# A change to a kernel

A Trainium2 kernel in raw Bass. Each change is traced through the code before it is run; then its result is given, and at the end why.

## The inputs

From the reference program:

~~~python
D_MODEL = 1024
BATCH = 1
SEQ = 512
DEPTH = 2
GRID_W = 64
CTX_LEN = 256
HEAD_DIM = 64
NA_HEADS = 4
NA_WIN_R = 8
NA_WIN_C = 16
NA_QCB = 16
NA_BAND = 32
FNET_GROUPS = 4
FNET_GROUP_DIM = 64
SWA_HEADS = 4
SWA_KV_HEADS = 2
SWA_WINDOW = 128
SWA_BLOCK = 128
HGRN_HEADS = 4
HGRN_DK = 64
HGRN_DV = 64
HGRN_CHUNK = 64
ROPE_THETA = 10000.0
EPS = 1e-6
W_A = NA_HEADS * HEAD_DIM
W_B = FNET_GROUPS * FNET_GROUP_DIM
W_C = SWA_HEADS * HEAD_DIM
W_C_KV = SWA_KV_HEADS * HEAD_DIM
W_DK = HGRN_HEADS * HGRN_DK
W_DV = HGRN_HEADS * HGRN_DV
D_MIX = W_A + W_B + W_C + W_DV
IN_SPLITS = (W_A, W_A, W_A, W_B, W_C, W_C_KV, W_C_KV, W_DK, W_DK, W_DK, W_DV, W_DV)
D_IN = sum(IN_SPLITS)
D_FF = -(-8 * D_MODEL // (3 * 256)) * 256
kernel_name = "hybrid_natten_fnet_swa_hgrn2_dit"
F32 = jnp.float32
_drawn_inputs = setup_inputs
def setup_inputs(seed: int = 0) -> dict:
    key = jax.random.key(seed)
    ks = jax.random.split(key, 20)
    nrm = lambda k, shape, s: jax.random.normal(k, shape, F32) * s
    return {
        'x': nrm(ks[0], (BATCH, SEQ, D_MODEL), 1.0),
        'c': nrm(ks[1], (BATCH, D_MODEL), 1.0),
        'ctx': nrm(ks[2], (BATCH, CTX_LEN, D_MODEL), 1.0),
        'c_ctx': nrm(ks[3], (D_MODEL,), 1.0),
        'w_ada': nrm(ks[4], (DEPTH, D_MODEL, 6 * D_MODEL), 0.5 * D_MODEL ** -0.5),
        'b_ada': nrm(ks[5], (DEPTH, 6 * D_MODEL), 0.02),
        'g_pre_mix': 1.0 + nrm(ks[6], (DEPTH, D_MODEL), 0.1),
        'g_post_mix': 1.0 + nrm(ks[7], (DEPTH, D_MODEL), 0.1),
        'g_pre_ffn': 1.0 + nrm(ks[8], (DEPTH, D_MODEL), 0.1),
        'g_post_ffn': 1.0 + nrm(ks[9], (DEPTH, D_MODEL), 0.1),
        'w_in': nrm(ks[10], (DEPTH, D_MODEL, D_IN), D_MODEL ** -0.5),
        'w_out': nrm(ks[11], (DEPTH, D_MIX, D_MODEL), D_MIX ** -0.5),
        'na_rpb': nrm(ks[12], (DEPTH, NA_HEADS, 2 * NA_WIN_R - 1, 2 * NA_WIN_C - 1), 0.2),
        'w_fnet': nrm(ks[13], (DEPTH, W_B, W_B), W_B ** -0.5),
        'swa_sink': nrm(ks[14], (DEPTH, SWA_HEADS), 1.0),
        'hgrn_lb_logits': nrm(ks[15], (2, DEPTH, W_DK), 1.0),
        'hgrn_norm_g': 1.0 + nrm(ks[16], (DEPTH, W_DV), 0.1),
        'w_ffn_in': nrm(ks[17], (DEPTH, D_MODEL, 2 * D_FF), D_MODEL ** -0.5),
        'w_ffn_out': nrm(ks[18], (DEPTH, D_FF, D_MODEL), D_FF ** -0.5),
    }
def setup_inputs(seed=0):
    import zlib
    import numpy as np
    out = dict(_drawn_inputs(seed))
    spreads = {}
    factors = {'na_rpb': 8.0, 'swa_sink': 8.0, 'hgrn_lb_logits': 3.341}
    for name, (base, spread) in spreads.items():
        noise = np.random.default_rng([zlib.crc32(name.encode()), seed]).standard_normal(out[name].shape)
        drawn = base * np.exp(spread * noise) if base else spread * noise
        out[name] = __import__('jax').numpy.asarray(drawn.astype(out[name].dtype))
    for name, factor in factors.items():
        out[name] = (out[name] * factor).astype(out[name].dtype)
    return out
~~~

## The kernel

This version passes the check below. Parts that the changes do not touch are left out, as marked.

~~~python
from contextlib import ExitStack
import numpy as np
import concourse.bass as bass
from concourse import mybir
from concourse.alu_op_type import AluOpType as ALU
ACT = mybir.ActivationFunctionType
AX_X = mybir.AxisListType.X
F32 = mybir.dt.float32
F32R = mybir.dt.float32r
U8 = mybir.dt.uint8
P = 128
D = 1024
NC = D // P
LAT, CTX = 512, 256
TOK = LAT + CTX
# ... lines 16 to 23 left out
N_PROJ, N_PROJ_CTX = 22, 12
ADA_ORDER = tuple(range(12)) + tuple(range(16, 40)) + tuple(range(12, 16))
PROJ_ORDER = (tuple(range(FF, QA)) + tuple(range(QD, N_PROJ)) + tuple(range(FF)) + tuple(range(QS, QD))
              + tuple(range(QA, QS)))
N_ALONE = 8
PAIRS_ALONE, PAIRS_BETWEEN, QUARTERS_AT = 8, 4, 12
FFN_CHUNKS = (8, 8, 6)
RING = 3
N_OUT = NC
# ... lines 33 to 38 stand in the diff
BAND = 32
BAND0 = (0, 8, 24, 32)
LEVELS = 7
ROOT_TABLES = "natural_log_exp_and_others"
KEYS = 640
STREAMS = ((0, LAT, 0), (LAT, TOK, 1))
# ... lines 45 to 48 left out
def tile_counts(layer):
    g = layer * 49
    at = {"proj": g}
# ... lines 52 to 54 left out
    for p, kc in enumerate(FFN_CHUNKS):
# ... lines 56 to 65 left out
STEP_AT = (0, 7, 10, 14, 16, 19) + tuple(19 + 3 * n for n in range(1, 13)) + \
# ... lines 67 to 92 left out
def hybrid_kernel(nc, xT, cvec, wstream, adaT, badaT, gT, rpb, wf, sink, lbT, hgT, dftL, dftC, dftD, rotm,
                  rope, swamask, namask, lvmask, sqc, out):
    with ExitStack() as ctx:
        def sem(name):
            return ctx.enter_context(nc.semaphore(name))
# ... lines 98 to 102 left out
        def at(name, shape, dt, base, off=0):
            return nc.alloc_sbuf_tensor_at(name, shape, dt, offset=base + off)
        CH = TOK * 4
        r_x, r_h, r_big, r_f = region(NC * CH), region(2 * NC * CH), region(N_PROJ * CH), region(NC * CH)
        r_w, r_ada, r_cb = region(3 * 2 * D * 4), region(2 * D * 4), region(2 * D * 4)
# ... lines 108 to 110 left out
        h_hi = at("h_hi", [P, NC, TOK], F32R, r_h)
        h_lo = at("h_lo", [P, NC, TOK], F32R, r_h, NC * CH)
# ... lines 113 to 116 left out
        sq = at("sq", [P, 2, TOK], F32, r_big, 16 * CH)
        tmp = at("tmp", [P, 2, TOK], F32, r_big, 18 * CH)
        lnms = at("lnms", [P, TOK], F32, r_big, 20 * CH)
        rstd = at("rstd", [P, TOK], F32, r_big, 21 * CH)
        f_t = at("f_t", [P, NC, TOK], F32, r_f)
        raw = at("raw", [P, RING, D], F32, r_w)
        w_lo = at("w_lo", [P, RING, NC, P], F32R, r_w)
# ... lines 124 to 129 stand in the diff
            n = int(np.prod(shape[1:])) * (4 if dt == F32 else 1)
            small_top[0] += (n + 31) // 32 * 32
            assert small_top[0] <= 5700
            return at(name, shape, dt, r_sm, small_top[0] - (n + 31) // 32 * 32)
        consts = small("consts", [P, 3, P])
# ... lines 135 to 140 stand in the diff
        col_sc = small("col_sc", [P, NC, 2])
        col_gs = small("col_gs", [P, NC, 2])
        col_gg = small("col_gg", [P, NC, 2])
        eps_c = small("eps_c", [P, 1])
        sinks = small("sinks", [P, DEPTH, 4])
        sink8 = small("sink8", [P, DEPTH, 4])
        lbc = small("lbc", [P, 2, DEPTH, 2])
        lb = small("lb", [P, 2, 2])
        lb1 = small("lb1", [P, 2, 2])
        lbt = small("lbt", [P, 2, 2, 2])
        hgain = small("hgain", [P, DEPTH, 2])
        mx = small("mx", [P, 2, 2])
        nb = small("nb", [P, 3, 2])
        sums = small("sums", [P, 3, 2])
        rinv = small("rinv", [P, 3, 2])
        hmask = small("hmask", [P, LEVELS - 1, HD], U8)
        ident64 = small("ident64", [P, HD])
# ... lines 158 to 164 left out
        s_sb = at("s_sb", [P, 3, 2, 656], F32, r_h)
        pt_sb = at("pt_sb", [P, 2, 2 * KEYS], F32, r_h, 15744)
        na_b = at("na_b", [P, 9, 256], F32, u_at, FF * CH + 8704)
        na_v = at("na_v", [P, 2, 2, 256], F32, r_f, 2 * CH + 2048)
# ... lines 169 to 180 left out
        hk_l = pair("hk", lambda l: [P, 2, TOK], lambda p: (r_x, 2 * p * CH), lambda p: (r_f, 2 * p * CH))
        ha_l = pair("ha", lambda l: [P, 2, TOK], lambda p: (r_x, (4 + 2 * p) * CH), lambda p: (r_f, (4 + 2 * p) * CH))
        hq_l = pair("hq", lambda l: [P, 2, (TOK, LAT)[l]], lambda p: (r_f, 2 * p * CH), lambda p: (r_cb, 4096 * p))
        hs_l = pair("hs", lambda l: [P, (TOK, LAT)[l]], lambda p: (r_f, (6 + p) * CH), lambda p: (r_ada, 2048 * p))
        hd_l = pair("hd", lambda l: [P, 2, (TOK, LAT)[l] // 2], lambda p: (r_f, (4 + p) * CH),
                    lambda p: (r_ada, 4096 + 2048 * p))
        ho_l = pair("ho", lambda l: [P, (TOK, LAT)[l]], lambda p: (r_f, (4 + p) * CH), lambda p: (r_ada, 4096 + 2048 * p))
        hst_l = pair("hst", lambda l: [P, 2, 6, P], lambda p: ((r_f, 4 * CH), (u_at, QD * CH))[p],
                     lambda p: ((r_ada, 0), (u_at, QD * CH))[p])
        hkt_l = hk_l
        hms_l = [at(f"hms{l}", [P, TOK], F32, *((r_x, 4 * CH), (r_f, 4 * CH))[l]) for l in range(DEPTH)]
        hv = [at(f"hv{p}", [P, 6, P], F32, u_at, (IV + p) * CH) for p in range(2)]
        hatt = [at(f"hatt{p}", [P, 2, TOK], F32, u_at, (FF + 2 * p) * CH) for p in range(2)]
        ada_junk = at("ada_junk", [P, D], F32, u_at, UB * CH)
        hmask_f = at("hmask_f", [P, 2 * LEVELS, P], F32, r_f)
        psum = ctx.enter_context(nc.psum_tensor("psum", [P, 4096], F32))
        ps = [psum[:, 1024 * i:1024 * i + 1024] for i in range(4)]
# ... lines 198 to 200 left out
        raw_ld = [sem(f"raw_loaded{u}") for u in range(RING)]
        w_hi_done, w_lo_done = sem("w_hi_done"), sem("w_lo_done")
        blk_done = sem("block_product_done")
        bank_free = [sem(f"block_bank_free{u}") for u in range(2)]
        hid_hi_done, hid_lo_done = sem("hid_hi_done"), sem("hid_lo_done")
        ada_ld = [sem(f"ada_loaded{u}") for u in range(2)]
        ada_done, ada_copied = sem("ada_products_done"), sem("ada_copied")
# ... lines 208 to 213 stand in the diff
        sq_sum = sem("squares_summed")
        ada_0_ld = [sem(f"ada_first_loaded{k}") for k in range(ADA_FIRST)]
        ada_0_done = sem("ada_first_done")
        sq_ready, sq_used = sem("squares_ready"), sem("squares_used")
        rstd_ready = sem("rstd_ready")
        scaled = sem("scaled_ready")
        hhi_ready, hlo_ready = sem("h_hi_ready"), sem("h_lo_ready")
        x_upd, pn_m = sem("x_updated"), sem("post_norm_scaled")
        mix_done = sem("mixer_done")
        fn_ld, fn_a, fn_abe = sem("fnet_loaded"), sem("fnet_channels"), sem("fnet_channels_copied")
        fn_t, fn_te, fn_o = sem("fnet_tokens"), sem("fnet_tokens_folded"), sem("fnet_out")
        fn_s, fn_sc = sem("fnet_sine_sums"), sem("fnet_sine_sums_copied")
        at_ld, rope_ld = sem("swa_masks_loaded"), sem("rope_tables_loaded")
        na_ld = [sem(f"na_bias_loaded{u}") for u in range(2)]
        na_mask = sem("na_mask_loaded")
        na_bias, na_st = sem("na_bias_ready"), sem("na_block_staged")
        at_pre, at_pre_c = sem("attention_v_transposed"), sem("attention_v_copied")
        rope_p, rope_d = sem("rope_rotated"), sem("rope_done")
        at_s, at_m, at_n, at_p = sem("scores"), sem("score_max"), sem("score_max_negated"), sem("probs")
        at_r, at_k = sem("prob_sums_inverted"), sem("sink_column_restored")
        at_t, at_tc, at_pv = sem("probs_transposed"), sem("probs_t_copied"), sem("pv_done")
        at_q, at_o = sem("probs_scaled"), sem("attention_out_copied")
        nv_t, nv_c = sem("na_v_transposed"), sem("na_v_copied")
        hg_ld, hg_gate, hg_mc = sem("hgrn_masks_loaded"), sem("hgrn_gates"), sem("hgrn_masks_converted")
        hg_f = sem("hgrn_gates_bounded")
        def by_pair(name):
            return [sem(f"{name}{p}") for p in range(2)]
# ... lines 241 to 281 left out
        def facing(rows, m, blocks):
            step, n = rows.ap[1]
            return bass.AP(rows.tensor, rows.offset, [list(rows.ap[0]), [step + m, 2], [2 * m, blocks], [1, m]])
        def decay_across(l, p, i, off, blocks, back):
            a, rows = totals(l, p, i, off)
            m = 1 << i
            if back:
                return bass.AP(a.tensor, a.offset + rows + 1, [list(a.ap[0]), [-rows - 1, 2], [2, blocks], [0, m]])
            return bass.AP(a.tensor, a.offset + 1, [list(a.ap[0]), [rows - 1, 2], [2, blocks], [0, m]])
        LEVEL_AT = [0, 0] + [TOK - (TOK >> i) for i in range(1, LEVELS)]
        def tile_source(k):
            for l in range(DEPTH):
                b = k - 2 * TP[l]["proj"]
                if 0 <= b < N_PROJ:
                    return k - b + PROJ_ORDER[b]
            return k
        STEPS = [steps_after(l) for l in range(DEPTH)]
        def first_units(k):
            return ada_0[0][:, 2 * k:2 * k + 2] if k < 6 else ada_0[1][:, 2 * k - 12:2 * k - 10]
        @block.sync
        def _(sp):
# ... lines 303 to 314 stand in the diff
                    sp.dma_start(raw[:, k % RING], wstream[tile_source(k)]).then_inc(raw_ld[k % RING], 16)
            def bias_table(l, cb):
                if cb >= 2:
                    sp.wait_ge(na_bias, 4 * l + cb - 1)
                for rq in range(ROWS):
                    off = (l * 15 + 7 - rq) * 4 * RPB_W + BAND0[cb] - 16 * cb + RPB_PAD
                    src = bass.AP(rpb.tensor, off, [[1, 16], [RPB_W, 4 * ROWS], [1, BAND]])
                    dst = na_r[16 * rq:16 * rq + 16, cb % 2].rearrange("p (n c) -> p n c", c=BAND)
                    sp.dma_start(dst, src).then_inc(na_ld[cb % 2], 16)
            def attention_tables(l):
                sp.wait_ge(mix_done, MIXERS * l + 1)
                sp.dma_start(sw_r[:], rotm).then_inc(rope_ld, 16)
                sp.dma_start(sw_cs[:], rope).then_inc(rope_ld, 16)
# ... lines 328 to 334 stand in the diff
                first_out = 2 * TP[l]["wout"]
                stream(first, first_out)
                attention_tables(l)
                stream(first_out, first_out + RING)
                sp.wait_ge(blk_done, first_out)
                sp.dma_start(sw_m[:], swamask).then_inc(at_ld, 16)
                for cb in range(2, 4):
                    bias_table(l, cb)
                first = first_out + RING
            stream(first, N_TILES)
            outT = out.rearrange("(c p) t -> p c t", p=P)
            for c in range(0, NC, 2):
                sp.wait_ge(x_upd, 2 * DEPTH * NC - NC + c + 2)
                sp.dma_start(outT[:, c:c + 2], x[:, c:c + 2, 0:LAT]).then_inc(s_out, 16)
            sp.wait_ge(s_out, 16 * NC // 2)
        @block.gpsimd
        def _(pool):
            def ada_loads(p0, n):
                for q in range(p0, p0 + n):
                    for u in range(2):
                        pool.wait_ge(ada_done, 4 * q + (2 * u - 1))
                        pool.dma_start(ada_w[:, u], adaT[2 * ADA_ORDER[q] + (2 * ADA_FIRST + u)]).then_inc(ada_ld[u], 16)
# ... lines 357 to 361 left out
            def squares(g0, b0, n, T):
                for b in range(b0, min(b0 + n, N_OUT - 1)):
                    pool.wait_ge(bank_free[b % 2], g0 + b // 2 + 2)
                    f = f_t[:, b, 0:T]
                    link(pool.tensor_tensor(sq[:, 1 if b == 0 else 0, 0:T], f, f, ALU.mult))
                    if b:
                        link(pool.tensor_tensor(sq[:, 1, 0:T], sq[:, 1, 0:T], sq[:, 0, 0:T], ALU.add))
                    if b == N_OUT - 2:
                        pool.sem_inc(sq_sum, 1)
# ... lines 371 to 386 stand in the diff
                if l == 0:
                    ada_loads(1, PAIRS_ALONE + PAIRS_BETWEEN - 1)
                def stage(cb):
                    if cb >= 2:
                        pool.wait_ge(at_s, unit0["na", l] + 2 * (cb - 1))
# ... lines 392 to 411 left out
                if l == 0:
                    pool.wait_ge(mix_done, 2)
                    for k in range(2):
                        half = xT.rearrange("(k c p) t -> k p c t", k=2, p=P)[k]
                        pool.dma_start(x[:, NC // 2 * k:NC // 2 * (k + 1)], half).then_inc(x_back, 16)
# ... lines 417 to 425 left out
        def _(act):
# ... lines 427 to 431 left out
            def split_hi(k):
                if k < N_TILES:
                    act.wait_ge(raw_ld[k % RING], 16 * (k // RING + 1))
                    act.activation(w_hi[:, k % RING].rearrange("p c n -> p (c n)"), raw[:, k % RING], ACT.Copy)\
                       .then_inc(w_hi_done, 1)
# ... lines 437 to 443 left out
            def project(l, b):
# ... lines 445 to 447 left out
                act.activation(as_product(u_t[:, blk, 0:T], T), product_of(ps[b % 2], T),
                               ACT.Silu if blk >= QD else ACT.Copy).then_inc(bank_free[b % 2], 1)
# ... lines 450 to 468 left out
            def recurrence(l):
                T = width[l]
                hk, hs, hd, hkt, hms = hk_l[l], hs_l[l], hd_l[l], hkt_l[l], hms_l[l]
                def stage_keys(i, p):
# ... lines 473 to 480 left out
                    act.activation(hs[p][:, 0:T].rearrange("p (n two m) -> p two n m", two=2, m=m),
                                   facing(hk[p][:], m, T // (2 * m)), ACT.Copy).then_inc(hg_s[p], 1)
# ... lines 483 to 510 left out
                for d in (1, 0):
                    for p in range(2):
                        act.wait_ge(hg_kt[p], 2 * l + 2 - d)
                        act.activation(hkt[p][:, d], ps[2 + p][:, 0:TOK], ACT.Copy).then_inc(hg_ktc[p], 1)
# ... lines 515 to 517 left out
                for p in range(2):
                    act.wait_ge(hg_o[p], l + 1)
                    act.activation(hatt[p][:, 1, 0:T], ps[2 + p][:, 0:T], ACT.Copy)
                    act.activation(hkt[p][:, 0, 0:T], ps[2 + p][:, 0:T], ACT.Square).then_inc(hg_sq[p], 1)
                    yield
                for p in range(2):
# ... lines 524 to 526 left out
                    act.sem_inc(hg_rs[p], 1)
# ... lines 528 to 533 left out
            def ffn_in(g0, n, T):
                for i in range(n):
# ... lines 536 to 539 left out
                    act.activation(as_product(tmp[:, 0, 0:T], T), product_of(ps[0], T), ACT.Silu)\
# ... lines 541 to 543 left out
                    act.activation(hid_hi[:, i, 0:T], tmp[:, 1, 0:T], ACT.Copy).then_inc(hid_hi_done, 1)
            nsq, nn = [0], [0]
            def mean_square(src, T, ready):
                for c in range(NC):
                    ready(c)
                    if nsq[0] >= 2:
                        act.wait_ge(sq_used, nsq[0] - 1)
                    act.activation(sq[:, c % 2, 0:T], src[:, c, 0:T], ACT.Square).then_inc(sq_ready, 1)
                    nsq[0] += 1
                inverse_root(T)
            def inverse_root(T):
                act.wait_ge(sq_used, nsq[0])
                link(act.activation(lnms[:, 0:T], ps[2][:, 0:T], ACT.Ln, bias=eps_c[:, 0:1], scale=1.0 / D))
                act.activation(rstd[:, 0:T], lnms[:, 0:T], ACT.Exp, scale=-0.5).then_inc(rstd_ready, 1)
            def late_mean_square(T):
                act.activation(lnms[:, 0:T], f_t[:, NC - 1, 0:T], ACT.Square).then_inc(sq_ready, 1)
                nsq[0] += 1
# ... lines 561 to 566 stand in the diff
                        nn[0] += 1
                        act.activation(h_hi[:, c, lo:hi], tmp[:, c % 2, lo:hi], ACT.Identity,
                                       bias=col_sh[:, c, v:v + 1]).then_inc(hhi_ready, 1)
            def attention(l):
                tiles = attention_tiles(l)
                u0 = unit0["na", l]
                U, s_swa = 2 * len(tiles), 2 * len(attention_plan("na", l))
                k0 = sum(2 * len(attention_plan("swa", m)) for m in range(l))
                for s in range(U + 2):
                    if s >= 2:
# ... lines 577 to 581 left out
                        act.activation(pt_sb[:, v % 2, 0:2 * n], pt_ps[:, 0:2 * n], ACT.Copy).then_inc(at_tc, 1)
# ... lines 583 to 588 left out
                        for j in range(2):
                            p = s_sb[:, s % 3, j, KEYS - n:last]
                            act.activation(p, p, ACT.Exp, bias=nb[:, s % 3, j:j + 1], scale=SCALE,
                                           accum_out=sums[:, s % 3, j:j + 1]).then_inc(at_p, 1)
            for u in range(2):
                act.sem_inc(bank_free[u], 1)
# ... lines 595 to 610 stand in the diff
                    pre_norm(TOK, lambda c: act.wait_ge(x_upd, 2 * l * NC - NC + c + 1))
                projections(l)
                attention(l)
                def sine_sums(b):
                    act.wait_ge(fn_s, 2 * l + b + 1)
                    for lo, n, _, z in folded_streams(T):
                        act.activation(fn_z[b][:, z + 1:z + n // 2], ps[b][:, 512 + z + 1:512 + z + n // 2], ACT.Copy)\
                           .then_inc(fn_sc, 1)
                for j in range(T // P):
                    act.wait_ge(fn_a, sum(width[:l]) // P + j + 1)
                    act.activation(fn_ab[:, j], ps[j % 2][:, 0:512], ACT.Copy).then_inc(fn_abe, 1)
                for n, c in enumerate(MIX_ORDER):
# ... lines 623 to 625 left out
                    act.activation(h_hi[:, c, 0:T], f_t[:, c, 0:T], ACT.Copy).then_inc(hhi_ready, 1)
# ... lines 627 to 630 left out
                pre_norm(T, lambda c: act.wait_ge(x_upd, 2 * l * NC + c + 1))
                for p, kc in enumerate(FFN_CHUNKS):
# ... lines 633 to 643 left out
        def _(pe):
# ... lines 645 to 651 left out
            def side_by_side(g0, rhs_hi, rhs_lo, kc, T, ready, order):
                for u in range(2):
                    pe.wait_ge(w_lo_done, 2 * g0 + u + 1)
# ... lines 655 to 661 left out
            def product_phase(g0, n, rhs_hi, rhs_lo, kc, T, ready=None, order=range(NC)):
                if ready:
                    side_by_side(g0, rhs_hi, rhs_lo, kc, T, ready, order[:kc])
                for b in range(2 if ready else 0, 2 * n):
                    pe.wait_ge(w_lo_done, 2 * g0 + b + 1)
# ... lines 667 to 670 left out
            def projections(l, ready):
# ... lines 672 to 674 left out
                for b in range(2, N_PROJ):
                    pe.wait_ge(w_lo_done, 2 * g0 + b + 1)
# ... lines 677 to 683 left out
            nsq = [0]
            def mean_square(T):
                for c in range(NC):
                    pe.wait_ge(sq_ready, nsq[0] + 1)
                    for lo, hi, _ in STREAMS[:2 if T == TOK else 1]:
                        mm = pe.matmul(ps[2][:, lo:hi], ones, sq[:, c % 2, lo:hi], start=c == 0, stop=c == NC - 1)
                    mm.then_inc(sq_used, 1)
                    nsq[0] += 1
            late = [0]
            def late_mean_square(T):
# ... lines 694 to 698 left out
                mm.then_inc(sq_used, 1)
# ... lines 700 to 847 left out
            def recurrence(l):
# ... lines 849 to 894 left out
                for p in range(2):
# ... lines 896 to 898 left out
                    for c in range(T // P):
                        o = ps[2 + p][:, P * c:P * c + P]
# ... lines 901 to 911 left out
                for p in range(2):
                    pe.wait_ge(hg_sq[p], l + 1)
                    for lo, hi, _ in STREAMS[:2 if T == TOK else 1]:
                        mm = pe.matmul(ps[2 + p][:, lo:hi], blockones, hkt[p][:, 0, lo:hi], start=True, stop=True)
                    mm.then_inc(hg_ms[p], 1)
                    yield
                yield from attention_prepared(l)
            hh = [0]
            def chunks_split(parts):
# ... lines 921 to 931 stand in the diff
                attention(l)
                fourier(l)
                product_phase(tp["wout"], N_OUT // 2, h_hi, h_lo, NC, T, chunks_split(1), MIX_ORDER)
                late_mean_square(T)
                mean_square(T)
                ready = chunks_split(2 if full[l] else 1)
                for p, kc in enumerate(FFN_CHUNKS):
# ... lines 939 to 944 left out
        def _(dve):
# ... lines 946 to 950 left out
            def split_lo(k):
                if k < N_TILES:
                    dve.wait_ge(w_hi_done, k + 1)
                    dve.tensor_tensor(w_lo[:, k % RING].rearrange("p c n -> p (c n)"), raw[:, k % RING],
                                      w_hi[:, k % RING].rearrange("p c n -> p (c n)").bitcast(F32), ALU.subtract)\
                       .then_inc(w_lo_done, 1)
            def ada_quarters(q, junk):
                l, ql = (ADA_ORDER[q] + ADA_FIRST) // (N_ADA // 2), (ADA_ORDER[q] + ADA_FIRST) % (N_ADA // 2)
                dve.wait_ge(ada_copied, q + 1)
                for u in range(2):
                    dve.wait_ge(ada_ld[u], 16 * q + 16)
                    for v in range(2):
                        dve.wait_ge(ada_done, 4 * q + (2 * u + v + 1))
                        dve.tensor_tensor_reduce(junk, ada_w[:, u], c_b[:, v], 1.0, 0.0, ALU.mult, ALU.add,
# ... lines 965 to 968 left out
                dst = ada_c[l][:].rearrange("p n v -> p (n v)")[:, 4 * ql:4 * ql + 4]
                dve.tensor_copy(dst, ada_t[:].rearrange("p u v -> p (u v)")).then_inc(ada_copied, 1)
                yield
            def ada_pair(q):
                for _ in ada_quarters(q, ps[3][:]):
                    pass
# ... lines 975 to 977 left out
            def lo_phase(g0, n, ada=(0, 0), add=False, T=TOK):
                for i in range(n):
                    for u in range(2):
                        k = 2 * (g0 + i) + u
                        split_lo(k + 2)
                        if add:
                            dve.wait_ge(blk_done, k + 1)
                            dst = f_t[:, 2 * i + u, 0:T]
                            dve.tensor_tensor(as_product(dst, T), as_product(dst, T), product_of(ps[u], T), ALU.add)\
                               .then_inc(bank_free[u], 1)
                    if i < ada[1]:
                        ada_pair(i + ada[0])
            def ffn_in(g0, q0, n, T, ada):
# ... lines 991 to 1003 stand in the diff
                    if i < ada[1]:
                        ada_pair(i + ada[0])
            def cols(l, chunk0, dst):
                b = bada[:, l, chunk0:chunk0 + NC].unsqueeze(2).to_broadcast([P, NC, 2])
                link(dve.tensor_tensor(dst[:], ada_c[l][:, chunk0:chunk0 + NC], b, ALU.add))
# ... lines 1009 to 1011 left out
            def pre_norm(l, sh, sc, g, T):
                cols(l, sh, col_sh)
                cols(l, sc, col_sc)
                link(dve.scalar_tensor_tensor(col_gs[:], col_sc[:], 1.0, gain(l, g), ALU.add, ALU.mult))
                nrs[0] += 1
                dve.wait_ge(rstd_ready, nrs[0])
                st = STREAMS[:2 if T == TOK else 1]
                for c in range(NC + 1):
                    if c >= 2:
                        dve.wait_ge(hlo_ready, nlo[0])
                    if c < NC:
                        for lo, hi, v in st:
                            dve.scalar_tensor_tensor(tmp[:, c % 2, lo:hi], x[:, c, lo:hi], col_gs[:, c, v:v + 1],
                                                     rstd[:, lo:hi], ALU.mult, ALU.mult).then_inc(scaled, 1)
                    if c:
                        for lo, hi, v in st:
                            nhi[0] += 1
                            nlo[0] += 1
                            dve.wait_ge(hhi_ready, nhi[0])
                            dve.scalar_tensor_tensor(h_lo[:, c - 1, lo:hi], tmp[:, (c - 1) % 2, lo:hi],
                                                     col_sh[:, c - 1, v:v + 1], h_hi[:, c - 1, lo:hi].bitcast(F32),
                                                     ALU.add, ALU.subtract).then_inc(hlo_ready, 1)
                dve.wait_ge(hlo_ready, nlo[0])
            def post_norm(l, gt, g, T):
# ... lines 1036 to 1040 left out
                for c in range(NC + 1):
                    if c < NC:
                        for lo, hi, v in st:
                            dve.scalar_tensor_tensor(f_t[:, c, lo:hi], f_t[:, c, lo:hi], col_gg[:, c, v:v + 1],
                                                     rstd[:, lo:hi], ALU.mult, ALU.mult).then_inc(pn_m, 1)
# ... lines 1046 to 1063 left out
            def attention_prepared(l):
                sw_t, sw_v = sw_t_l[l], sw_v_l[l]
                dve.wait_ge(at_pre, l + 1)
                dve.tensor_copy(sw_v[:].rearrange("p j d -> p (j d)"), ps[3][:, 0:TOK]).then_inc(at_pre_c, 1)
                yield
                dve.wait_ge(rope_ld, 32 * (l + 1))
                for n, blk in enumerate((KS, QS, QS + 1)):
# ... lines 1071 to 1075 left out
                    dve.tensor_tensor(u_t[:, blk, 0:LAT], sw_t[:, 0], sw_t[:, 1], ALU.add).then_inc(rope_d, 1)
# ... lines 1077 to 1089 left out
            def attention(l):
# ... lines 1091 to 1093 left out
                def score_max(s):
# ... lines 1095 to 1115 left out
                    if kind == "na":
                        dve.tensor_scalar(nb[:, s % 3], mx[:, s % 2], -SCALE, None, ALU.mult).then_inc(at_n, 1)
                    else:
                        a = s % 2
                        dve.scalar_tensor_tensor(nb[:, s % 3], mx[:, s % 2], -SCALE, sinks[:, l, a:4 - a:3 - 2 * a],
                                                 ALU.mult, ALU.min).then_inc(at_n, 1)
                def normalise(v):
# ... lines 1123 to 1129 left out
                    for j in range(2):
                        p = s_sb[:, v % 3, j, KEYS - n:KEYS]
                        dve.tensor_scalar(p, p, rinv[:, v % 3, j:j + 1], None, ALU.mult).then_inc(at_q, 1)
# ... lines 1133 to 1164 left out
                dve.sem_inc(mix_done, 1)
            def level_masks():
                dve.wait_ge(hg_ld, 16)
                for g in range(2):
                    r, t = slice(64 * g, 64 * g + 64), slice(64 * g, 64 * g + 64)
                    dve.tensor_tensor(hmask[r], hmask_f[r, 0:LEVELS - 1, t], hmask_f[r, LEVELS:2 * LEVELS - 1, t], ALU.add)\
                       .then_inc(hg_mc, 1)
                link(dve.tensor_tensor(ident64[:], ident[:, 0:64], ident[:, 64:128], ALU.add))
                dve.wait_ge(hg_mc, 2)
            def projections(l):
# ... lines 1175 to 1183 stand in the diff
                    for k in range(NC):
                        if l == 0 and k % 4 == 2 and 0 <= b - QUARTERS_AT < 2 * PAIRS_BETWEEN:
                            next(quarters)
                        if k == NC // 2:
                            split_lo(2 * g0 + b + 2)
                        for _ in range(STEPS[l][b][k]):
                            next(steps)
            def recurrence(l):
# ... lines 1192 to 1200 left out
                def keys_up(i, p):
# ... lines 1202 to 1204 left out
                    dve.tensor_tensor(k, k, decay_across(l, p, i, LEVEL_AT[i], nbk, False), ALU.mult).then_inc(hg_u[p], 1)
                def queries_up(i, p):
# ... lines 1207 to 1209 left out
                    dve.tensor_tensor(q, q, decay_across(l, p, i, LEVEL_AT[i], nq, True), ALU.mult).then_inc(hg_q[p], 1)
                def mask_in(i, p):
# ... lines 1212 to 1214 left out
                    dve.copy_predicated(compact(p), mask, halves(ps[2 + p])).then_inc(hg_m[p], 1)
                for p in range(2):
                    dve.wait_ge(hg_v[p], l + 1)
                    dve.tensor_copy(hv[p][:].rearrange("p c d -> p (c d)"), ps[2 + p][:, 0:TOK]).then_inc(hg_vc[p], 1)
                    dve.wait_ge(hg_gate, 2 * l + p + 1)
                    for d in range(2 if l else 0):
# ... lines 1221 to 1223 left out
                        dve.sem_inc(hg_f, 1)
                    dve.tensor_tensor(ho[p][:, 0:T], hk[p][:, 0, 0:T], hk[p][:, 1, 0:T], ALU.add).then_inc(hg_init[p], 1)
# ... lines 1226 to 1236 left out
                    dve.sem_inc(hg_t[p], 1)
# ... lines 1238 to 1252 left out
                for d in (1, 0):
                    for p in range(2):
                        yield
                    for p in range(2):
# ... lines 1257 to 1265 left out
                        dve.sem_inc(hg_st[p], 1)
# ... lines 1267 to 1269 left out
                for p in range(2):
# ... lines 1271 to 1274 left out
                    if p:
                        dve.sem_inc(mix_done, 1)
                    yield
                yield from attention_prepared(l)
            def fourier(l):
                T = width[l]
                for b in range(2):
# ... lines 1282 to 1290 left out
                    for lo, n, _, z in st:
                        cosines = ps[b][:, z:z + n // 2 + 1]
                        dve.tensor_tensor(fn_f[:, b, lo:lo + n // 2 + 1], cosines, fn_z[b][:, z:z + n // 2 + 1], ALU.add)
                        ins = dve.tensor_tensor(backwards(fn_f[:, b, lo + n // 2 + 1:lo + n]), cosines[:, 1:n // 2],
                                                fn_z[b][:, z + 1:z + n // 2], ALU.subtract)
                    ins.then_inc(fn_te, 1)
                for n in range(2):
                    dve.wait_ge(fn_o, 2 * l + n + 1)
                    ins = dve.tensor_copy(f_t[:, 2 + n, 0:T], ps[2 + n][:, 0:T])
                ins.then_inc(mix_done, 1)
            def gate_bounds():
                link(dve.tensor_scalar(sink8[:], sinks[:], 1.0 / SCALE, None, ALU.mult))
                dve.tensor_scalar(sinks[:], sinks[:], -1.0, None, ALU.mult)
                link(dve.tensor_tensor(lb[:], lbc[:, :, 0], lbc[:, :, 1], ALU.max))
                for j in range(2):
                    ins = dve.tensor_tensor(lbt[:, j], lbc[:, :, j], lb[:], ALU.subtract)
                ins.then_inc(consts_done, 1)
                dve.wait_ge(consts_done, 3)
                link(dve.tensor_tensor(lb1[:], lbt[:, 0], lbt[:, 1], ALU.add))
                link(dve.reciprocal(lb1[:], lb1[:]))
                link(dve.tensor_tensor(lb[:], lbt[:, 1], lb1[:], ALU.mult))
                link(dve.tensor_tensor(lb1[:], lbt[:, 0], lb1[:], ALU.mult))
            dve.memset(eps_c[:], EPS).then_inc(consts_done, 1)
# ... lines 1314 to 1344 stand in the diff
                attention(l)
                for n, c in enumerate(MIX_ORDER):
                    if n == NC - 2:
                        fourier(l)
                    nhi[0] += 1
                    nlo[0] += 1
                    dve.wait_ge(hhi_ready, nhi[0])
                    dve.tensor_tensor(h_lo[:, c, 0:T], f_t[:, c, 0:T], h_hi[:, c, 0:T].bitcast(F32),
                                      ALU.subtract).then_inc(hlo_ready, 1)
                for i in range(N_OUT // 2):
                    for u in range(2):
                        split_lo(2 * tp["wout"] + 2 * i + u + 2)
# ... lines 1357 to 1360 left out
                pre_norm(l, SH2, SC2, G_PRE_FFN, T)
                for p, kc in enumerate(FFN_CHUNKS):
# ... lines 1363 to 1365 left out
                    lo_phase(tp["out", p], N_OUT // 2, ada=a, add=p > 0, T=T)
# ... lines 1367 to 1451 left out
~~~

## The check

Each version is built for the chip and then run in the instruction-level simulator with its race detector on. The run must end, and the outputs must be finite and agree with the reference within bounds. A version can fail by a data race, a semaphore race, a deadlock, NaN or inf, wrong values, a read of memory that it has not written, or a refusal by the build. The simulator fills memory that was never written with NaN and refuses most reads of bytes that still belong to an earlier tile.

## Change 1, to the kernel above

~~~diff
--- before.py
+++ after.py
@@ -33,6 +33,9 @@
 SH1, SC1, GT1, SH2, SC2, GT2 = (NC * i for i in range(6))
 N_ADA = 6 * NC
 ADA_FIRST = (SC1 + NC) // 2
+ON_TENSOR = (3, 5, 7, 9, 11, 13)
+ON_VECTOR = tuple(k for k in range(2 * ADA_FIRST) if k not in ON_TENSOR)
+SPLITS_AFTER = 3
 G_PRE_MIX, G_POST_MIX, G_PRE_FFN, G_POST_FFN = range(4)
 RPB_W = 64
 RPB_PAD = 16
@@ -124,6 +127,7 @@
         w_hi = at("w_hi", [P, RING, NC, P], F32R, r_w, RING * D * 4)
         ada_0 = [at("ada_0a", [P, 12, D], F32, r_big), at("ada_0b", [P, 4, D], F32, r_f)]
         ada_w = at("ada_w", [P, 2, D], F32, r_ada)
+        ada_0t = at("ada_0t", [P, 2, D], F32, r_f, 4 * D * 4)
         c_b = at("c_b", [P, 2, D], F32, r_cb)
         small_top = [0]
         def small(name, shape, dt=F32):
@@ -135,6 +139,7 @@
         ones, ident, blockones = consts[:, 0], consts[:, 1], consts[:, 2]
         ada_c = [small(f"ada_c{l}", [P, N_ADA, 2]) for l in range(DEPTH)]
         ada_t = small("ada_t", [P, 2, 2])
+        c_col = small("c_col", [P, NC, 2])
         bada = small("bada", [P, DEPTH, N_ADA])
         gcol = small("gcol", [P, DEPTH, 4, NC])
         col_sh = small("col_sh", [P, NC, 2])
@@ -208,6 +213,9 @@
         x_back = sem("x_loaded_again")
         x_ld = [sem(f"x_loaded{k}") for k in range(2)]
         s_in, s_cin, s_cb = sem("inputs_loaded"), sem("c_loaded"), sem("c_activated")
+        s_sqc, s_col, s_colb = sem("squares_loaded"), sem("c_columns_loaded"), sem("c_columns_activated")
+        x_sq, x_sum, x_sums = sem("x_squares_ready"), sem("x_square_added"), sem("x_squares_summed")
+        ada_0_t, ada_0_tc, ada_0_m = sem("ada_first_turned"), sem("ada_first_turned_copied"), sem("ada_first_products")
         s_out = sem("output_stored")
         consts_done = sem("small_consts_done")
         dve_chain, act_chain, pool_chain = sem("dve_chain"), sem("act_chain"), sem("pool_chain")
@@ -303,12 +311,14 @@
             for v in range(2):
                 sp.dma_start(c_b[:, v], bass.AP(cvec.tensor, v * D, [[0, P], [1, D]])).then_inc(s_cin, 16)
             for k in range(ADA_FIRST):
-                if k == ADA_FIRST // 2 + 1:
-                    sp.wait_ge(x_ld[0], 16)
                 sp.dma_start(first_units(k), adaT[2 * k:2 * k + 2].rearrange("u p d -> p u d")).then_inc(ada_0_ld[k], 16)
-                if k == ADA_FIRST // 2:
-                    for u in range(RING):
+                if k < 2:
+                    half = xT.rearrange("(k c p) t -> k p c t", k=2, p=P)[k]
+                    sp.dma_start(x[:, NC // 2 * k:NC // 2 * (k + 1)], half).then_inc(x_ld[k], 16)
+                if k == 1:
+                    for u in range(2):
                         sp.dma_start(raw[:, u], wstream[tile_source(u)]).then_inc(raw_ld[u], 16)
+            sp.dma_start(raw[:, 2], wstream[tile_source(2)]).then_inc(raw_ld[2], 16)
             def stream(k0, k1):
                 for k in range(k0, k1):
                     sp.wait_ge(blk_done, k - RING + 1)
@@ -328,7 +338,7 @@
                 sp.dma_start(na_m[:], namask).then_inc(na_mask, 16)
                 for cb in range(2):
                     bias_table(l, cb)
-            sp.wait_ge(ada_0_done, 4 * ADA_FIRST)
+            sp.wait_ge(ada_0_done, 2 * len(ON_VECTOR) + 1)
             sp.dma_start(hmask_f[:], lvmask).then_inc(hg_ld, 16)
             first = RING
             for l in range(DEPTH):
@@ -371,16 +381,20 @@
             def folded_tables(dst, table, n):
                 pool.dma_start(dst[:, :, 0:n // 2 + 1], table[:, :, 0, 0:n // 2 + 1]).then_inc(fn_ld, 16)
                 pool.dma_start(dst[:, :, n // 2 + 1:n], table[:, :, 1, 1:n // 2]).then_inc(fn_ld, 16)
-            pool.dma_start(consts[:], sqc.rearrange("k p n -> p k n")).then_inc(s_in, 16)
-            pool.wait_ge(ada_0_ld[0], 16)
-            for k in range(2):
-                half = xT.rearrange("(k c p) t -> k p c t", k=2, p=P)[k]
-                pool.dma_start(x[:, NC // 2 * k:NC // 2 * (k + 1)], half).then_inc(x_ld[k], 16)
+            pool.dma_start(c_col[:], bass.AP(cvec.tensor, 0, [[1, P], [P, NC], [D, 2]])).then_inc(s_col, 16)
+            pool.dma_start(consts[:], sqc.rearrange("k p n -> p k n")).then_inc(s_sqc, 16)
             pool.dma_start(bada[:], badaT).then_inc(s_in, 16)
             pool.dma_start(gcol[:], gT).then_inc(s_in, 16)
             pool.dma_start(sinks[:], bass.AP(sink.tensor, 0, [[0, P], [4, DEPTH], [1, 4]])).then_inc(s_in, 16)
             pool.dma_start(lbc[:], lbT).then_inc(s_in, 16)
             pool.dma_start(hgain[:], hgT).then_inc(s_in, 16)
+            for c in range(1, NC):
+                pool.wait_ge(x_sq, c + 1)
+                left = sq[:, 0] if c == 1 else tmp[:, 0]
+                pool.tensor_tensor(tmp[:, 0], left, sq[:, c % 2], ALU.add).then_inc(x_sum, 1)
+                pool.wait_ge(x_sum, c)
+            pool.sem_inc(x_sums, 1)
+            pool.wait_ge(ada_0_ld[ADA_FIRST - 1], 16)
             for u in range(2):
                 pool.dma_start(ada_w[:, u], adaT[2 * ADA_FIRST + u]).then_inc(ada_ld[u], 16)
             for l in range(DEPTH):
@@ -561,6 +575,8 @@
                 inverse_root(T)
             def pre_norm(T, ready):
                 mean_square(x, T, ready)
+                modulate(T)
+            def modulate(T):
                 for c in range(NC):
                     for lo, hi, v in STREAMS[:2 if T == TOK else 1]:
                         act.wait_ge(scaled, nn[0] + 1)
@@ -595,16 +611,37 @@
             act.wait_ge(s_cin, 32)
             act.activation(c_b[:].rearrange("p v d -> p (v d)"), c_b[:].rearrange("p v d -> p (v d)"),
                            ACT.Silu).then_inc(s_cb, 1)
+            act.wait_ge(s_col, 16)
+            act.activation(c_col[:], c_col[:], ACT.Silu).then_inc(s_colb, 1)
             act.preload_act_table_set(ROOT_TABLES)
+            def x_squares(half):
+                act.wait_ge(x_ld[half], 16)
+                for c in range(NC // 2 * half, NC // 2 * (half + 1)):
+                    if c >= 2:
+                        act.wait_ge(x_sum, c - 1)
+                    act.activation(sq[:, c % 2], x[:, c], ACT.Square).then_inc(x_sq, 1)
+            def turned_copy(n):
+                act.wait_ge(ada_0_t, n + 1)
+                if n >= 2:
+                    act.wait_ge(ada_0_m, n - 1)
+                act.activation(ada_0t[:, n % 2], ps[n % 2][:], ACT.Copy).then_inc(ada_0_tc, 1)
+            x_squares(0)
+            turned_copy(0)
+            x_squares(1)
             for u in range(2):
                 act.wait_ge(raw_ld[u], 16)
                 act.activation(w_hi[:, u].rearrange("p c n -> p (c n)"), raw[:, u], ACT.Copy).then_inc(w_hi_done, 1)
+            for n in range(1, len(ON_TENSOR) - 1):
+                turned_copy(n)
             for l in range(DEPTH):
                 tp, T = TP[l], width[l]
                 if l == 0:
-                    act.wait_ge(s_in, 16 * 6)
                     act.wait_ge(consts_done, 1)
-                    pre_norm(TOK, lambda c: act.wait_ge(x_ld[2 * c // NC], 16))
+                    nsq[0] += 1
+                    inverse_root(TOK)
+                    turned_copy(len(ON_TENSOR) - 1)
+                    act.wait_ge(s_in, 16 * 5)
+                    modulate(TOK)
                     act.wait_ge(consts_done, 2)
                     act.activation(lbt[:], lbt[:], ACT.Exp).then_inc(consts_done, 1)
                 else:
@@ -921,11 +958,40 @@
                 base = hh[0]
                 hh[0] += NC * parts
                 return lambda k: pe.wait_ge(hlo_ready, base + (k + 1) * parts)
+            def first_modulation():
+                def turn(n):
+                    k = ON_TENSOR[n]
+                    pe.wait_ge(ada_0_ld[k // 2], 16)
+                    if n >= 2:
+                        pe.wait_ge(ada_0_tc, n - 1)
+                    for j in range(NC):
+                        mm = pe.transpose(ps[n % 2][:, P * j:P * j + P], first_units(k // 2)[:, k % 2, P * j:P * j + P], ident)
+                    mm.then_inc(ada_0_t, 1)
+                def products(n):
+                    pe.wait_ge(ada_0_tc, n + 1)
+                    for j in range(NC):
+                        mm = pe.matmul(ps[2][:, TOK + 2 * n:TOK + 2 * n + 2], ada_0t[:, n % 2, P * j:P * j + P], c_col[:, j],
+                                       start=j == 0, stop=j == NC - 1)
+                    mm.then_inc(ada_0_m, 1)
+                pe.wait_ge(s_sqc, 16)
+                turn(0)
+                pe.wait_ge(s_colb, 1)
+                for n in range(1, len(ON_TENSOR)):
+                    if n == len(ON_TENSOR) - 1:
+                        pe.wait_ge(x_sums, 1)
+                        for lo, hi, _ in STREAMS:
+                            mm = pe.matmul(ps[2][:, lo:hi], ones, tmp[:, 0, lo:hi], start=True, stop=True)
+                        mm.then_inc(sq_used, 1)
+                        nsq[0] += 1
+                    turn(n)
+                    products(n - 1)
+                products(len(ON_TENSOR) - 1)
             for l in range(DEPTH):
                 tp, T = TP[l], width[l]
                 if l == 0:
-                    pe.wait_ge(s_in, 16 * 6)
-                mean_square(TOK)
+                    first_modulation()
+                else:
+                    mean_square(TOK)
                 projections(l, chunks_split(2))
                 for u in range(2):
                     pe.wait_ge(bank_free[u], tp["wout"] + 1)
@@ -991,13 +1057,13 @@
                 for i in range(n):
                     k = 2 * (g0 + i)
                     split_lo(k + 2)
-                    split_lo(k + 3)
                     dve.wait_ge(blk_done, k + 2)
                     dve.wait_ge(bank_free[0], i + (g0 + 2))
                     dve.wait_ge(hid_lo_done, i + (q0 + 1))
                     dve.wait_ge(hid_hi_done, i + (q0 + 1))
                     dve.tensor_tensor(as_product(tmp[:, 1, 0:T], T), as_product(tmp[:, 0, 0:T], T), product_of(ps[1], T),
                                       ALU.mult).then_inc(bank_free[1], 1)
+                    split_lo(k + 3)
                     dve.wait_ge(hid_hi_done, i + (q0 + 2))
                     dve.tensor_tensor(hid_lo[:, i, 0:T], tmp[:, 1, 0:T], hid_hi[:, i, 0:T].bitcast(F32),
                                       ALU.subtract).then_inc(hid_lo_done, 1)
@@ -1175,9 +1241,10 @@
                 g0 = TP[l]["proj"]
                 for b in range(N_ALONE):
                     split_lo(2 * g0 + b + 2)
-                    if l == 0 and b < N_ALONE - 1:
-                        ada_pair(b + 1)
+                    if l == 0:
+                        ada_pair(b)
                 if l == 0:
+                    gate_bounds()
                     level_masks()
                 steps, quarters = recurrence(l), pairs_between()
                 for b in range(N_ALONE, N_PROJ):
@@ -1314,31 +1381,29 @@
             for count in (hid_hi_done, hid_lo_done, ada_done, ada_copied):
                 dve.sem_inc(count, 1)
             dve.wait_ge(s_cb, 1)
-            for k in range(2 * ADA_FIRST):
-                if k % 2 == 0:
-                    dve.wait_ge(ada_0_ld[k // 2], 16)
+            for n, k in enumerate(ON_VECTOR):
+                dve.wait_ge(ada_0_ld[k // 2], 16)
                 for v in range(2):
-                    if 2 * k + v:
-                        dve.wait_ge(ada_0_done, 2 * k + v)
+                    if 2 * n + v:
+                        dve.wait_ge(ada_0_done, 2 * n + v)
                     dve.tensor_tensor_reduce(ps[3][:], first_units(k // 2)[:, k % 2], c_b[:, v], 1.0, 0.0, ALU.mult,
                                              ALU.add, ada_c[0][:, k, v:v + 1]).then_inc(ada_0_done, 1)
-            for u in range(2):
-                dve.wait_ge(w_hi_done, u + 1)
-                dve.tensor_tensor(w_lo[:, u].rearrange("p c n -> p (c n)"), raw[:, u],
-                                  w_hi[:, u].rearrange("p c n -> p (c n)").bitcast(F32), ALU.subtract)\
-                   .then_inc(w_lo_done, 1)
-            dve.wait_ge(s_in, 16 * 6)
+                if n == SPLITS_AFTER - 1:
+                    for u in range(2):
+                        split_lo(u)
+            dve.wait_ge(ada_0_m, len(ON_TENSOR))
+            dve.tensor_copy(ada_c[0][:, ON_TENSOR[0]:ON_TENSOR[-1] + 1:2],
+                            ps[2][:, TOK:TOK + 2 * len(ON_TENSOR)].rearrange("p (n v) -> p n v", v=2)).then_inc(ada_0_done, 1)
+            dve.wait_ge(s_in, 16 * 5)
+            dve.wait_ge(s_sqc, 16)
             for k in range(2):
                 dve.wait_ge(x_ld[k], 16)
-            dve.wait_ge(ada_0_done, 4 * ADA_FIRST)
+            dve.wait_ge(ada_0_done, 2 * len(ON_VECTOR) + 1)
             for l in range(DEPTH):
                 tp, T = TP[l], width[l]
                 if l:
                     dve.wait_ge(ada_copied, 41)
                 pre_norm(l, SH1, SC1, G_PRE_MIX, TOK)
-                if l == 0:
-                    ada_pair(0)
-                    gate_bounds()
                 projections(l)
                 for u in range(2):
                     dve.wait_ge(bank_free[u], tp["wout"] + 1)
~~~

### Trace

1. Hunks in diff order.
 - Constants: `ON_TENSOR` has six units, `ON_VECTOR` ten of sixteen (`ADA_FIRST` = (8+8)//2 = 8), `SPLITS_AFTER` = 3.
 - Buffers: `ada_0t` in `r_f` at 16384; `c_col` in the small region.
 - Semaphores: ten new names for squares, columns, turned units and products; three of them reach the sync or Vector queues directly.
 - Sync: x halves and `raw[0..1]` are loaded among the first units, `raw[2]` after them; the `ada_0_done` wait becomes 21.
 - Pool: loads `c_col` and `consts`, sums squares of x into `tmp[:, 0]`, then waits `ada_0_ld[7]`.
 - Scalar: `pre_norm` is split, with new `modulate`, `x_squares` and `turned_copy`; layer 0 is reordered.
 - Tensor: `first_modulation` uses `ps[0..1]` for transposes and `ps[2]` for sums and products.
 - Vector `ffn_in`: `split_lo(k + 3)` moves below the product.
 - Vector `projections`: `ada_pair(b)` runs for all eight b, and `gate_bounds()` moves here, after the loop.
 - Vector prelude: ten units, `split_lo` of 0 and 1 after the third, a copy out of `ps[2]`; `gate_bounds()` and `ada_pair(0)` leave the main loop.

2. Does `ada_0t` fit? `ada_0b` takes 4 × 4096 = 16384 bytes of `r_f`, and `ada_0t` takes 8192, ending at 24576. `region(NC * CH)` is 8 × 3072 = 24576. `ada_0a` ends at 49152 = 16·CH, just where `sq` begins. These do not overlap.

 The growth of the small region is `c_col`, 64 bytes against an assert of 5700.

3. Squares of x. Scalar writes `sq[:, c % 2]`, waiting `x_sum` ≥ c−1 for c ≥ 2. Pool's add c waits `x_sq` ≥ c+1.
 - c = 2 overwrites `sq[:, 0]` only after add 1 (`x_sum` = 1).
 - c = 4 needs `x_sum` 3, and add 3 needs `x_sq` 4, already given.
 - c = 7 needs 6, and add 6 needs `x_sq` 7.

 Each Pool add is followed by `pool.wait_ge(x_sum, c)`, so the running sum in `tmp[:, 0]` is ordered, and `x_sums` rises after `x_sum` 7. The chain closes.

4. Turned units. `turn(n)` writes `ps[n % 2]` after `ada_0_tc` ≥ n−1, so copy n−2 has left the bank pair. `turned_copy(n)` waits `ada_0_t` ≥ n+1 and `ada_0_m` ≥ n−1, so products n−2 have read the slot. For n = 2 these are 1 and 1.

 Could the tensor and Scalar queues lock each other? Tensor at n = 5 waits `x_sums`, which needs Scalar's `x_squares(1)`. Scalar reaches that after `turned_copy(0)`, which needs only `turn(0)`. Then `turned_copy(1..4)` needs turns 1 to 4, issued before the sums. `inverse_root` needs `sq_used` 1 from the sums, and `turned_copy(5)` needs `turn(5)`, which waits `ada_0_tc` ≥ 4, already met. No cycle here.

5. Groups in `ps[2]`. `ps[2]` is columns 2048 to 3071, banks 4 and 5. Sums use 0:512 and 512:768; products use 768:780, in bank 5. Each group runs start to stop with no other group inside, so clearing the written-bits of the bank at each `start` loses no partial sum.

 A separate question is who else touches bank 5. `inverse_root` reads `ps[2][:, 0:768]` on Scalar after `sq_used` 1. `products(4)` waits `ada_0_tc` ≥ 5, met by `turned_copy(4)`, which precedes that read. So nothing orders `products(4)` against the `ACT.Ln` read of bank 5. The Trainium skill's PSUM page says two engines in one bank and quadrant at the same moment collide even at disjoint columns. The eight transposes of `turn(5)` stand between, so overlap in time is doubtful, but they order nothing between the two engines.

6. Vector's prelude. `split_lo(0)` and `split_lo(1)` wait `w_hi_done` 1 and 2. Scalar provides exactly two, from `for u in range(2)` with `.then_inc(w_hi_done, 1)`, before its `turned_copy(1)`. Scalar's way there needs `x_ld`, `turned_copy(0)` and `raw_ld`, none depending on Vector. `ada_0_done` reaches 20 from ten units times two, then 21 from the copy, which matches both waiters. `s_in` carries five loads now, with `consts` on `s_sqc`; both are waited for.

7. The moved `gate_bounds()`. What waits for it? Scalar's layer 0 ends with `act.wait_ge(consts_done, 2)`, then the `ACT.Exp` of `lbt`, and only afterwards `projections(l)`. `consts_done` gets 1 from `dve.memset(eps_c[:], EPS)` and its second increment from `ins.then_inc(consts_done, 1)` inside `gate_bounds`. The third is the `Exp` itself. So Scalar stands at that wait until Vector is inside `gate_bounds`.

8. What must Vector do first? After `pre_norm` it enters `projections(0)`:
 `for b in range(N_ALONE): split_lo(2 * g0 + b + 2)`.
 With `g0` = 0, trip b = 0 calls `split_lo(2)`, whose line is `dve.wait_ge(w_hi_done, k + 1)`, that is, 3. `gate_bounds()` comes only after trip b = 7, which wants `w_hi_done` 10.

9. Who raises `w_hi_done` to 3? Only Scalar increments it: the prelude gives 2, and the rest comes through `split_hi(k)`. Is `split_hi(2)` perhaps called before the `consts_done` wait?

 The printed Scalar prelude holds `x_squares(0)`, `turned_copy(0)`, `x_squares(1)`, two high splits and copies 1 to 4. Layer 0 then has `inverse_root`, `turned_copy(5)` and `modulate(TOK)`. The body of `modulate` is fully printed and has no `split_hi`, nor has `inverse_root`. Hence tile 2 is split no earlier than `projections(l)`, behind the wait. Where inside `projections` it happens is left out, but every such place is after the wait.

10. The cycle is complete. Scalar waits `consts_done` ≥ 2 with the value 1; Vector waits `w_hi_done` ≥ 3 with the value 2. Each queue is in order, so neither reaches the instruction that would free the other. In the version before, `gate_bounds()` preceded `projections(l)` on Vector, so the second increment came before `split_lo(2)`. The move removed exactly that.

11. Remaining places. In `ffn_in`, `split_lo(k + 3)` comes after the `bank_free[1]` increment; the Scalar lines beside it are partly left out, and it lies beyond the stop. `ada_pair(0)` at b = 0 follows `split_lo(2)`, so it is not reached either.

12. Weighing: step 5 leaves two accesses to bank 5 unordered. The cycle of step 10 holds on every schedule, in layer 0 before any projection block after the first pair can proceed. The forecast is a deadlock, with Scalar and Vector each waiting on the other.

Verdict before the run: it deadlocks (chance of passing: 3 in 100).

### Result

The version was refused by the build.

~~~text
ValueError: Your last dimension for in_cvec ap.ap=[[1, 128], [128, 8], [1024, 2]] isn't contiguous! This results in O(n) DMAs for 1 element each. Fix or silence with `dma_start(..., allow_slow_non_contiguous=True)` or `with nc.allow_non_contiguous_dma(reason=...)`, which add [1, 1] padding
  line 1514, in kernel: hybrid_kernel(nc, **args, out=out)
  line 360, in hybrid_kernel: @block.gpsimd
  line 384, in _: pool.dma_start(c_col[:], bass.AP(cvec.tensor, 0, [[1, P], [P, NC], [D, 2]])).then_inc(s_col, 16)
~~~

## Trying a fix

The message refuses Pool's `c_col` load: its source pattern `[[1, 128], [128, 8], [1024, 2]]` ends in step 1024, so each of the 2048 elements is a separate run. That new line set it off; without the last dimension the step would still be 128. This repair supplies the columns without a scattered load. After `s_cb`, every partition of `c_b` holds the activated c, so a matmul of each 128-wide block with `ident[:, 0:1]` puts that block on the partitions. This needs no new buffer. Two faults found by the trace stand behind the refusal: the cycle of step 10, cured by calling `gate_bounds()` before `split_lo(2)`, and step 5's bank 5 overlap, cured by issuing `products(4)` before the sums. No other printed load of the change ends in a step.

~~~diff
--- before.py
+++ after.py
@@ -382,5 +382,4 @@
                 pool.dma_start(dst[:, :, 0:n // 2 + 1], table[:, :, 0, 0:n // 2 + 1]).then_inc(fn_ld, 16)
                 pool.dma_start(dst[:, :, n // 2 + 1:n], table[:, :, 1, 1:n // 2]).then_inc(fn_ld, 16)
-            pool.dma_start(c_col[:], bass.AP(cvec.tensor, 0, [[1, P], [P, NC], [D, 2]])).then_inc(s_col, 16)
             pool.dma_start(consts[:], sqc.rearrange("k p n -> p k n")).then_inc(s_sqc, 16)
             pool.dma_start(bada[:], badaT).then_inc(s_in, 16)
@@ -612,6 +611,7 @@
             act.activation(c_b[:].rearrange("p v d -> p (v d)"), c_b[:].rearrange("p v d -> p (v d)"),
                            ACT.Silu).then_inc(s_cb, 1)
-            act.wait_ge(s_col, 16)
-            act.activation(c_col[:], c_col[:], ACT.Silu).then_inc(s_colb, 1)
+            act.wait_ge(s_col, 1)
+            act.activation(c_col[:].rearrange("p c v -> p (c v)"), ps[2][:, TOK + 16:TOK + 16 + 2 * NC],
+                           ACT.Copy).then_inc(s_colb, 1)
             act.preload_act_table_set(ROOT_TABLES)
             def x_squares(half):
@@ -975,8 +975,15 @@
                     mm.then_inc(ada_0_m, 1)
                 pe.wait_ge(s_sqc, 16)
+                pe.wait_ge(s_cb, 1)
+                for j in range(NC):
+                    for v in range(2):
+                        o = TOK + 16 + 2 * j + v
+                        mm = pe.matmul(ps[2][:, o:o + 1], c_b[:, v, P * j:P * j + P], ident[:, 0:1], start=True, stop=True)
+                mm.then_inc(s_col, 1)
                 turn(0)
                 pe.wait_ge(s_colb, 1)
                 for n in range(1, len(ON_TENSOR)):
                     if n == len(ON_TENSOR) - 1:
+                        products(n - 1)
                         pe.wait_ge(x_sums, 1)
                         for lo, hi, _ in STREAMS:
@@ -985,5 +992,6 @@
                         nsq[0] += 1
                     turn(n)
-                    products(n - 1)
+                    if n < len(ON_TENSOR) - 1:
+                        products(n - 1)
                 products(len(ON_TENSOR) - 1)
             for l in range(DEPTH):
@@ -1240,4 +1248,6 @@
             def projections(l):
                 g0 = TP[l]["proj"]
+                if l == 0:
+                    gate_bounds()
                 for b in range(N_ALONE):
                     split_lo(2 * g0 + b + 2)
@@ -1245,5 +1255,4 @@
                         ada_pair(b)
                 if l == 0:
-                    gate_bounds()
                     level_masks()
                 steps, quarters = recurrence(l), pairs_between()
~~~

The scattered load is gone. The sixteen columns occupy 784:800 of `ps[2]`, apart from 768:780, and `s_colb` orders their copy before any product or sum in that bank. Scalar now waits for Tensor, which needs only `s_sqc` and `s_cb`, so no cycle arises. `products(4)` needs copy 4, which precedes `inverse_root`. The new risks are the one-column matmuls and left-out lines that a race may touch; a pass is likelier than not. Chance of passing: 72 in 100.

The patched version deadlocked.

~~~text
DeadlockException: Deadlock detected!
simulate(): machine quiescent with 54 timeline(s) still parked — deadlock:
  core 0 I-13646: parked on SemWait { wait: SyncWait { sync_type: semaphore, id: 146, ant_name: Some("rstd_ready"), wait_mode: sem_ge_imm, wait_value: Some(2), wait_reg: None }, receive_overhead_ns: 7 }
  core 0 I-13647: parked on DeviceAcquire { device: Engine { engine: DVE, component: WAIT_STAGE }, role: OTHER, parts: DeviceParts { mask: 65535, mode: 0 } }
  core 0 I-13648: parked on DeviceAcquire { device: Engine { engine: DVE, component: WAIT_STAGE }, role: OTHER, parts: DeviceParts { mask: 65535, mode: 0 } }
  core 0 I-13649: parked on DeviceAcquire { device: Engine { engine: DVE, component: WAIT_STAGE }, role: OTHER, parts: DeviceParts { mask: 65535, mode: 0 } }
[cut]
~~~

### A second try, on top of the first

The run shows the first fault gone: the build accepts the version and layer 0's first norm passes. Another fault that it hid now shows. Vector is parked on `rstd_ready` ≥ 2, layer 0's first post-norm; the list of other waiters is cut. That increment follows `late_mean_square` and `inverse_root` on Scalar, which need Tensor's second `sq_used`. In `mean_square`, Tensor's `nsq` counts `sq_ready`: each wait is for `nsq[0] + 1`. Change 1's `first_modulation` adds one to it, yet `x_squares` raises `x_sq` and never `sq_ready`. The left-out lines of Tensor's `late_mean_square` likely wait the same way, for 2, while Scalar's late square raises only 1. Scalar's own `nsq` counts `sq_used`, rightly raised by the sums. The repair drops Tensor's increment alone.

~~~diff
--- before.py
+++ after.py
@@ -990,5 +990,4 @@
                             mm = pe.matmul(ps[2][:, lo:hi], ones, tmp[:, 0, lo:hi], start=True, stop=True)
                         mm.then_inc(sq_used, 1)
-                        nsq[0] += 1
                     turn(n)
                     if n < len(ON_TENSOR) - 1:
~~~

Tensor's count of `sq_ready` then starts at zero, so the late square's single increment meets a wait for 1, and the later eight squares meet 2 to 9. Scalar still waits for `sq_used` 2, one from the sums and one from the late product. No printed line of Tensor uses `nsq` for anything else. The remaining risk is in the left-out lines, and in races or wrong values after this point that the stop has hidden; a pass is likelier than not. Chance of passing: 80 in 100.

The patched version passed the check.

The pass bears out Tensor's extra count, though the wait in `late_mean_square` was a guess at left-out lines. The two patches together cure the refused load and the extra count; they were not run on a chip. They add order, among other places, in these two: Scalar's `x_squares(0)` now stands behind Tensor's column matmuls, and the sums behind `products(4)`, which waits for Scalar's `turned_copy(4)`. They also take back one move of the change, since `gate_bounds()` again comes before layer 0's `split_lo(2)`. The moves of `gate_bounds()` and `products(4)` were not tested alone. Raising `sq_ready` once on Scalar would also have matched the counts.

## Why change 1 failed

In raw Bass, the builder rejects a DMA whose last dimension is not contiguous unless the call or a context explicitly allows it; neither appears at the `c_col` load. The Trainium skill's DMA page gives the reason: a strided last dimension lowers to one descriptor per element. Before the change there was no `c_col`, and `c_b` is read in rows that end in `[1, D]`.

The second fault follows another rule: a counter that sets the value of a wait has to advance only with increments of the semaphore that it counts. Before the change `mean_square` kept this in layer 0 too, with eight `sq_ready` increments on Scalar for eight counts on Tensor.

On a chip. The build refuses this version, so no program exists and nothing reaches a chip.

The trace in hindsight. Step 1 recorded only that Pool "loads `c_col` and `consts`", and no later step opened that new DMA, so its pattern was taken as legal. Step 12 therefore forecast a deadlock, where the build stopped first. The printed `[D, 2]` in last place, with D = 1024, beside `[1, 4]` for `sinks` and `[1, D]` for `c_b`, showed the odd one out.

Step 1 also miscounts: nine semaphore names are new, not ten, and of these only `s_sqc` and `ada_0_m` are waited for by Vector, none by sync.

Step 4 followed `sq_used` through the sums but did not compare Tensor's `nsq[0] += 1` with `sq_ready`, which `x_squares` does not raise.

Steps 7 to 10 hold against the printed lines. That deadlock was not run: the build stopped the failing version, and the patched version calls `gate_bounds()` before `split_lo(2)`.

Step 5's unordered access between `products(4)` and the `ACT.Ln` read in bank 5 was likewise not run. The patched version issues `products(4)` before the sums, and `inverse_root` waits for the sums.

To carry over. For each added DMA in raw Bass, whether its access pattern is built by hand or comes from a slice or a rearrangement, read its last dimension: if it holds more than one element at a step above 1 and no allowance is given, this builder refuses it before any ordering question arises. Where a change replaces a loop that fed a semaphore, check every counter kept beside it against the increments that remain.
